# A change to a kernel

A Trainium2 kernel in Tile. Each change is traced through the code before it is run; then its result is given, and at the end why.

## The inputs

From the reference program:

~~~python
D_MODEL = 1024
BATCH = 1
SEQ = 1024
DEPTH = 1
D_MIX = 2 * D_MODEL
CONV_W = D_MIX // 4
CONV_K = 31
RET_W = D_MIX // 4
RET_HEADS = 4
RET_HD = RET_W // RET_HEADS
RET_CHUNK = 128
MLA_W = D_MIX // 2
MLA_HEADS = 8
MLA_V_HD = MLA_W // MLA_HEADS
MLA_NOPE = 128
MLA_ROPE = 64
MLA_Q_RANK = 384
MLA_KV_RANK = 256
ATTN_BLOCK = 128
ROPE_BASE = 10000.0
EPS = 1e-6
OFF_RET = 2 * CONV_W
OFF_QLAT = OFF_RET + 3 * RET_W
OFF_KVLAT = OFF_QLAT + MLA_Q_RANK
OFF_KROPE = OFF_KVLAT + MLA_KV_RANK
OFF_GATE = OFF_KROPE + MLA_ROPE
N_IN = OFF_GATE + D_MIX
SPLIT_POINTS = (OFF_RET, OFF_QLAT, OFF_KVLAT, OFF_KROPE, OFF_GATE)
kernel_name = "hybrid_conv_retention_mla_encoder"
_drawn_inputs = setup_inputs
def setup_inputs(seed: int = 0) -> dict:
    key = jax.random.key(seed)
    ks = jax.random.split(key, 16)
    f32 = jnp.float32
    nrm = lambda k, shape, s: jax.random.normal(k, shape, f32) * s
    base_logit = jnp.log(2.0 ** (5.0 + jnp.arange(RET_HEADS, dtype=f32)) - 1.0)
    return {
        "x": nrm(ks[0], (BATCH, SEQ, D_MODEL), 1.0),
        "norm_g": 1.0 + nrm(ks[1], (DEPTH, D_MODEL), 0.02),
        "w_in": nrm(ks[2], (DEPTH, D_MODEL, N_IN), D_MODEL ** -0.5),
        "conv_dw_w": nrm(ks[3], (DEPTH, CONV_K, CONV_W), CONV_K ** -0.5),
        "conv_dw_b": nrm(ks[4], (DEPTH, CONV_W), 0.02),
        "conv_ln_g": 1.0 + nrm(ks[5], (DEPTH, CONV_W), 0.02),
        "conv_ln_b": nrm(ks[6], (DEPTH, CONV_W), 0.02),
        "ret_decay_logit": base_logit[None, None, :] + nrm(ks[7], (DEPTH, 2, RET_HEADS), 0.1),
        "mla_qa_g": 1.0 + nrm(ks[8], (DEPTH, MLA_Q_RANK), 0.02),
        "mla_w_uq": nrm(ks[9], (DEPTH, MLA_Q_RANK, MLA_HEADS * (MLA_NOPE + MLA_ROPE)), MLA_Q_RANK ** -0.5),
        "mla_kva_g": 1.0 + nrm(ks[10], (DEPTH, MLA_KV_RANK), 0.02),
        "mla_w_ukv": nrm(ks[11], (DEPTH, MLA_KV_RANK, MLA_HEADS * (MLA_NOPE + MLA_V_HD)), MLA_KV_RANK ** -0.5),
        "w_out": nrm(ks[12], (DEPTH, D_MIX, D_MODEL), D_MIX ** -0.5),
        "final_g": 1.0 + nrm(ks[13], (D_MODEL,), 0.02),
    }
def setup_inputs(seed=0):
    import zlib
    import numpy as np
    out = dict(_drawn_inputs(seed))
    spreads = {}
    factors = {'norm_g': 4.117,
     'conv_dw_b': 8.0,
     'conv_ln_g': 8.0,
     'conv_ln_b': 8.0,
     'mla_qa_g': 8.0,
     'mla_kva_g': 8.0,
     'final_g': 2.739}
    for name, (base, spread) in spreads.items():
        noise = np.random.default_rng([zlib.crc32(name.encode()), seed]).standard_normal(out[name].shape)
        drawn = base * np.exp(spread * noise) if base else spread * noise
        out[name] = __import__('jax').numpy.asarray(drawn.astype(out[name].dtype))
    for name, factor in factors.items():
        out[name] = (out[name] * factor).astype(out[name].dtype)
    return out
~~~

## The kernel

This version passes the check below. Parts that the changes do not touch are left out, as marked.

~~~python
from contextlib import ExitStack
import numpy as np
import concourse.bass as bass
import concourse.tile as tile
from concourse import bass_isa, mybir
F32 = mybir.dt.float32
F32R = mybir.dt.float32r
AF = mybir.ActivationFunctionType
ALU = mybir.AluOpType
AX = mybir.AxisListType
ADD, SUB, MUL, MAX = ALU.add, ALU.subtract, ALU.mult, ALU.max
P = 128
S = 1024
D = 1024
KT = D // P
HS = 512
CONV_K = 31
HALO = CONV_K // 2
NC_CONV = 4
RH = 4
C = 128
NCH = S // C
MH = 8
QT = 3
KVT = 2
NG = 16
EPS = 1e-6
KSCALE = 128.0 ** -0.5
SM_SCALE = 192.0 ** -0.5
UW = 256
NU = 21
VH_BUFS = 10
K_BUFS, Q_BUFS = 4, 2
P_BUFS, PT_BUFS = 2, 3
NWA = 5
NYA = 5
LTB = 3
PRO = ["up", "pp", "pp", "pv", "S", "S", "up", "pp"]
MAIN2 = ["pp", "pp"]
BG2 = ["qk", "up", "qk", "up", "qk", "pv"]
T18, T19 = 8, 8
XN = [4, 1, 1, 1, 1, 1, 1, 1]
LASTC = [(0, 0, 256), (1, 0, HS), (0, 256, HS)]
SQD = (7,)
W2_BUFS = 11
NWARM = 12
POOL_SPLIT = range(4, 18)
V_G, V_CW, V_CB, V_LG, V_LB, V_QG, V_KG = 0, 8, 132, 136, 140, 144, 147
NV = 149
def body(tc, xT, x, w_in, w_uqn, w_uqr, w_uk, w_uv, w_out, vecs, decay, final_g,
         t_ret, t_mla, t_idx, t_iota, idm, out):
    nc = tc.nc
    act, dve, pool, pe, sp = nc.scalar, nc.vector, nc.gpsimd, nc.tensor, nc.sync
    def stt(eng, o, a, s, b, op0, op1):
        eng.scalar_tensor_tensor(o, a, s, b, op0=op0, op1=op1)
    def tt(eng, o, a, b, op):
        eng.tensor_tensor(o, a, b, op=op)
    def split_l(eng, lo, src, hi, scale=1.0):
        stt(eng, lo, src, scale, hi.bitcast(F32), MUL, SUB)
    root = ExitStack()
    const = root.enter_context(tc.tile_pool(name="const", bufs=1, side="left"))
    psx = ExitStack()
    psp = [psx.enter_context(tc.tile_pool(name="psum", bufs=1, space=bass.MemoryType.PSUM))]
    PSB = {"qk": 3, "pp": 2, "pv": 1, "up": 2}
    cnt = [0]
    def ps(tag, w=HS):
        cnt[0] += 1
        return psp[0].tile([P, w], F32, name=f"ps{cnt[0]}", tag=tag, bufs=PSB[tag])
    MAIN = ["qk", "pp", "qk", "pp", "qk"]
    BG = ["up", "up", "pv"]
    rr = {"m": 0, "b": 0}
    def ps_main():
        rr["m"] += 1
        return ps(MAIN[rr["m"] % len(MAIN)])
    def ps_bg():
        rr["b"] += 1
        return ps(BG[rr["b"] % len(BG)])
    def mk(pl, shape, dt=F32, tag=None, bufs=None):
        cnt[0] += 1
        kw = {} if bufs is None else {"bufs": bufs}
        return pl.tile(shape, dt, name=f"{tag}{cnt[0]}", tag=tag, **kw)
    r_dram = tc.dram_tile([S], F32, name="r_dram")
    g_dram = [tc.dram_tile([P, S], F32, name=f"g_dram{i}") for i in range(NG)]
    y_dram = [tc.dram_tile([P, S], F32, name=f"y_dram{i}") for i in range(NG)]
    l_dram = [tc.dram_tile([P, S], F32, name=f"l_dram{i}") for i in range(QT + KVT + 1)]
    vec = mk(const, [P, NV], tag="vec")
    rcol = mk(const, [P, KT], tag="rcol")
    eps_c = mk(const, [P, 8], tag="epsc")
    pool.memset(eps_c, -0.5)
    cwh = mk(const, [P, NC_CONV * CONV_K], tag="cwh")
    ones = mk(const, [P, P], tag="ones")
    pool.memset(ones, 1.0)
    def rsqrt_col(o, a, scale, eps):
        pool.tensor_scalar(o, a, scale, eps, op0=MUL, op1=ADD)
        n = o.shape[-1]
        pool.tensor_tensor(o, o, eps_c[:, :n], op=ALU.pow)
    p1x = ExitStack()
    p1 = p1x.enter_context(tc.tile_pool(name="p1", bufs=1, side="left"))
    xH = [mk(p1, [P, S], F32R, tag=f"xH{k}") for k in range(KT)]
    xL = [mk(p1, [P, S], F32R, tag=f"xL{k}") for k in range(KT)]
    rbc = mk(p1, [P, S], tag="rbc")
    r0x = ExitStack()
    r0 = r0x.enter_context(tc.tile_pool(name="r0", bufs=1, side="right"))
    cvx = ExitStack()
    cv = cvx.enter_context(tc.tile_pool(name="cv", bufs=1, side="right"))
    ssx = mk(cv, [P, S], tag="cm")
    def load_x(k, n):
        tf = mk(cv, [P, S + 2 * HALO], tag="hp", bufs=4)[:, :S]
        g = vec[:, V_G + k:V_G + k + 1]
        for i in range(n):
            c = slice(i * S // n, (i + 1) * S // n)
            sp.dma_start(tf[:, c], xT[k * P:(k + 1) * P, c])
            if k == 0 and i == 0:
                pool.dma_start(vec, vecs)
                w0[0][2](0, 1)
            act.activation(xH[k][:, c], tf[:, c], AF.Identity, scale=g)
            split_l(dve, xL[k][:, c], tf[:, c], xH[k][:, c], g)
        xraw.append(tf)
    def sq_x(k):
        tf = xraw[k]
        if k == 0:
            act.activation(ssx, tf, AF.Square)
        else:
            act.activation(tf, tf, AF.Square)
            tt(dve if k in SQD else pool, ssx, ssx, tf, ADD)
    xraw = []
    def load_w(u, g, steps=()):
        hi = mk(p1, [P, 4, UW], F32R, tag="wh", bufs=4)
        lo = mk(p1, [P, 4, UW], F32R, tag="wl", bufs=4)
        t = mk(p1, [P, 4, UW], tag="wraw", bufs=2)
        def piece(a, b):
            sp.dma_start(t[:, a:b], w_in[u, g, :, a:b])
            act.copy(hi[:, a:b], t[:, a:b])
            split_l(dve, lo[:, a:b], t[:, a:b], hi[:, a:b])
        if steps is None:
            return hi, lo, piece
        sp.dma_start(t, w_in[u, g])
        act.copy(hi, t)
        if u in POOL_SPLIT:
            tt(pool, lo, t, hi.bitcast(F32), SUB)
        else:
            split_l(dve, lo, t, hi)
        return hi, lo
    def load_unit(u):
        pr = [load_w(u, 0), load_w(u, 1)]
        return [(pr[k // 4][0][:, k % 4, :], pr[k // 4][1][:, k % 4, :]) for k in range(KT)]
    def mm3(o, sh, sl, mh, ml, first, last, skip=False):
        pe.matmul(o, sh, mh, start=first, stop=False, skip_group_check=skip)
        pe.matmul(o, sh, ml, start=False, stop=False, skip_group_check=skip)
        pe.matmul(o, sl, mh, start=False, stop=last, skip_group_check=skip)
    a_half = {}
    def ev_conv(ci, hp):
        def ev(t, h, o):
            hs = slice(h * HS, (h + 1) * HS)
            if t == 0:
                a = mk(cv, [P, HS], tag="ca", bufs=4)
                dve.tensor_tensor(a, o, rbc[:, hs], op=MUL)
                a_half[ci, h] = a
            else:
                b = mk(cv, [P, HS], tag="cb", bufs=2)
                dve.tensor_tensor(b, o, rbc[:, hs], op=MUL)
                act.activation(b, b, AF.Tanh, scale=0.5)
                stt(dve, hp[:, HALO + h * HS:HALO + (h + 1) * HS], b, 1.0, a_half[ci, h], ADD, MUL)
        return ev
    def ev_gate(gi):
        def ev(t, h, o):
            hs = slice(h * HS, (h + 1) * HS)
            a = mk(p1, [P, HS], tag="ga", bufs=2)
            dve.tensor_tensor(a, o, rbc[:, hs], op=MUL)
            act.activation(a, a, AF.Silu)
            sp.dma_start(g_dram[gi + t][:, hs], a)
        return ev
    gpool = [p1, "ga", 2]
    def ev_gate_t(gi):
        def ev(t, h, o):
            hs = slice(h * HS, (h + 1) * HS)
            a = mk(gpool[0], [P, HS], tag=gpool[1], bufs=gpool[2])
            gpool[:] = gpool[3:] + gpool[:3]
            stt(dve, a, o, 0.5, rbc[:, hs], MUL, MUL)
            act.activation(o, a, AF.Tanh)
            stt(dve, a, o, 1.0, a, ADD, MUL)
            sp.dma_start(g_dram[gi + t][:, hs], a)
        return ev
    bg = []
    def tick(n):
        while n > 0 and bg:
            g = bg.pop(0)
            try:
                next(g)
                n -= 1
                if g in rrobin:
                    bg.append(g)
                else:
                    bg.insert(0, g)
            except StopIteration:
                pass
    rrobin = []
    def drain():
        tick(1 << 30)
    def run_unit(u, w, ev, nxt, per, hook=None):
        res = None
        for t in range(2):
            for h in range(2):
                o = ps(first8.pop(0)) if first8 else ps_main()
                for k in range(KT):
                    if rrobin:
                        tick((k + 1) * per // KT - k * per // KT)
                    wh, wl = w[k]
                    mm3(o, wh[:, t * P:(t + 1) * P], wl[:, t * P:(t + 1) * P],
                        xH[k][:, h * HS:(h + 1) * HS], xL[k][:, h * HS:(h + 1) * HS],
                        k == 0, k == KT - 1)
                if t == 0 and h == 0 and nxt < NU:
                    res = load_unit(nxt)
                ev(t, h, o)
                if not rrobin:
                    tick(per)
                if hook is not None and t == 0 and h == 0:
                    hook()
        return res
# ... lines 220 to 224 left out
    for i in range(NWARM):
        pe.matmul(oz[:, :P], wz, wz, start=True, stop=True)
    w0 = []
    for k in range(KT):
        if k % 4 == 0:
            w0.append(load_w(0, k // 4, None))
        if k == 1:
            w0[0][2](1, 2)
        elif k > 0 and k % 2 == 0:
            w0[k // 4][2](k % 4, k % 4 + 2)
        load_x(k, XN[k])
        wh, wl = w0[k // 4][0][:, k % 4, :], w0[k // 4][1][:, k % 4, :]
        n = S // 4 if XN[k] == 4 else HS
        for h in range(2):
            for c in range(0, HS, n):
                for t in range(2):
                    c0 = h * HS + c
                    mm3(o4[2 * t + h][:, c:c + n], wh[:, t * P:(t + 1) * P], wl[:, t * P:(t + 1) * P],
                        xH[k][:, c0:c0 + n], xL[k][:, c0:c0 + n], k == 0 and c == 0, k == KT - 1, True)
        if k > 0:
            sq_x(k - 1)
    sq_x(KT - 1)
    dve.tensor_scalar(cwh, vec[:, V_CW:V_CB], 0.5, None, op0=MUL)
    wn = load_unit(1)
    hps, accs = [], []
    for i in range(NC_CONV):
        hp = mk(cv, [P, S + 2 * HALO], tag="hp", bufs=4)
        pool.memset(hp[:, :HALO], 0.0)
        pool.memset(hp[:, HALO + S:], 0.0)
        hps.append(hp)
        accs.append(mk(cv, [P, S], tag="acc", bufs=4))
    def row_rsqrt(ss, scale, eps, o, d):
        col = mk(const, [P, KT], tag="rrc", bufs=2)
        c = ps_bg()
        for n in range(KT):
            pe.matmul(c[:, n:n + 1], ss.rearrange("p (q n) -> p n q", n=KT)[:, n, :], ones[:, 0:1], start=True, stop=True)
        dve.tensor_scalar(col, c[:, :KT], scale, eps, op0=MUL, op1=ADD)
        pool.tensor_tensor(col, col, eps_c[:, :KT], op=ALU.pow)
        sp.dma_start(d.rearrange("(p n) -> p n", n=KT), col)
        if o is not None:
            sp.dma_start(o, d.rearrange("(o s) -> o s", o=1).to_broadcast([P, S]))
    row_rsqrt(ssx, 1.0 / D, EPS, rbc, r_dram)
    sp.dma_start(rcol, r_dram.rearrange("(t p) -> p t", p=P))
    dec = mk(const, [P, 8], tag="dec")
    sp.dma_start(dec, decay.to_broadcast([P, 8]))
    lg = mk(const, [P, 8], tag="lg")
    e1 = mk(const, [P, 8], tag="e1")
    e2 = mk(const, [P, 8], tag="e2")
    e3 = mk(const, [P, 8], tag="e3")
    act.activation(e1, dec, AF.Abs)
    act.activation(e1, e1, AF.Exp, scale=-1.0)
    dve.tensor_scalar(e2, e1, 2.0, None, op0=ADD)
    dve.reciprocal(e2, e2)
    dve.tensor_tensor(e1, e1, e2, op=MUL)
    dve.tensor_tensor(e2, e1, e1, op=MUL)
    NT = 9
    dve.memset(e3, 1.0 / (2 * NT + 1))
    for i in range(NT - 1, -1, -1):
        dve.tensor_tensor(e3, e3, e2, op=MUL)
        dve.tensor_scalar(e3, e3, 1.0 / (2 * i + 1), None, op0=ADD)
    dve.tensor_tensor(e3, e3, e1, op=MUL)
    dve.tensor_scalar(dec, dec, 0.0, None, op0=ALU.min)
    stt(dve, lg, e3, -2.0, dec, MUL, ADD)
    cr_dram = tc.dram_tile([S], F32, name="cr_dram")
    cm = mk(cv, [P, S], tag="cm")
    va = mk(cv, [P, S], tag="va")
    def conv_gen(ci):
        hp, acc = hps[ci], accs[ci]
        wv = cwh[:, ci * CONV_K:(ci + 1) * CONV_K]
        dve.tensor_scalar(acc, hp[:, 0:S], wv[:, 0:1], vec[:, V_CB + ci:V_CB + ci + 1], op0=MUL, op1=ADD)
        yield
        for j in range(1, CONV_K):
            stt(dve, acc, hp[:, j:j + S], wv[:, j:j + 1], acc, MUL, ADD)
            yield
        if ci > 0:
            tt(dve, cm, accs[0] if ci == 1 else cm, acc, ADD)
            yield
# ... lines 302 to 337 left out
        wn = run_unit(u, wn, ev_conv(u, hps[u]), u + 1, 3)
# ... lines 339 to 341 left out
        wn = run_unit(u, wn, ev_gate(2 * (u - 4)), u + 1, 4)
    i2 = mk(const, [P, P], tag="i2")
    sp.dma_start(i2, idm[1])
    lss = mk(cv, [P, S], tag="lss")
    lsk = mk(cv, [P, S], tag="lsk")
    def ev_lat(i0):
        def ev(t, h, o):
            i = i0 + t
            hs = slice(h * HS, (h + 1) * HS)
            a = mk(cv, [P, HS], tag="ca", bufs=4)
            tt(dve, a, o, rbc[:, hs], MUL)
            sp.dma_start(l_dram[i][:, hs], a)
            if i < 5:
                dst = lss if i < QT else lsk
                if i in (0, QT):
                    act.activation(dst[:, hs], a, AF.Square)
                else:
                    sq = mk(cv, [P, HS], tag="cb", bufs=2)
                    act.activation(sq, a, AF.Square)
                    tt(pool, dst[:, hs], dst[:, hs], sq, ADD)
        return ev
    for u in range(8, 11):
        wn = run_unit(u, wn, ev_lat(2 * (u - 8)), u + 1, 4)
    lq_dram = tc.dram_tile([S], F32, name="lq_dram")
    lk_dram = tc.dram_tile([S], F32, name="lk_dram")
    for ss, n, d in ((lss, 384.0, lq_dram), (lsk, 256.0, lk_dram)):
        row_rsqrt(ss, 1.0 / n, EPS, None, d)
    def trig(pl, tag):
        c, s_ = mk(pl, [P, S], tag=tag, bufs=2), mk(pl, [P, S], tag=tag, bufs=2)
        sp.dma_start(c, t_ret[0])
        sp.dma_start(s_, t_ret[1])
        tt(pool, c, c, rbc, MUL)
        tt(pool, s_, s_, rbc, MUL)
        return c, s_
    def ev_rope(dst, tr, tmp):
        cosr, sinr = tr
        def ev(t, h, o):
            hs = slice(h * HS, (h + 1) * HS)
            a, b = tmp()
            dve.tensor_tensor(a, o, cosr[:, hs], op=MUL)
            dve.tensor_tensor(b[0:64], o[64:128], sinr[64:128, hs], op=MUL)
            dve.tensor_tensor(b[64:128], o[0:64], sinr[0:64, hs], op=MUL)
            tt(pool, dst[:, t, hs], a, b, ADD)
        return ev
    def run_v(u, w, nxt, vN, per):
        res = None
        for sp2 in range(4):
            o = ps_main()
            for j in range(2):
                st = 2 * sp2 + j
                for k in range(KT):
                    kk_ = j * KT + k
                    if rrobin:
                        tick((kk_ + 1) * per // 16 - kk_ * per // 16)
                    mm3(o[:, j * UW:(j + 1) * UW], xH[k][:, st * P:(st + 1) * P], xL[k][:, st * P:(st + 1) * P],
                        w[k][0], w[k][1], k == 0, k == KT - 1)
            if sp2 == 0 and nxt < NU:
                res = load_unit(nxt)
            for j in range(2):
                st = 2 * sp2 + j
                act.activation(vN[:, st, :], o[:, j * UW:(j + 1) * UW], AF.Identity, scale=rcol[:, st:st + 1])
            if not rrobin:
                tick(per)
        return res
    kT, qT, vN = [None, None], [None, None], [None, None]
    kT[0], qT[0] = mk(r0, [P, 2, S], tag="k0"), mk(r0, [P, 2, S], tag="q0")
    vN[0] = mk(r0, [P, NCH, UW], tag="v0")
    tr0 = trig(cv, "xn")
    tmp0 = lambda: (mk(cv, [P, HS], tag="ca", bufs=4), mk(cv, [P, HS], tag="ca", bufs=4))
    wn = run_unit(11, wn, ev_rope(kT[0], tr0, tmp0), 12, 4)
    wn = run_unit(12, wn, ev_rope(qT[0], tr0, tmp0), 13, 4)
    wn = run_v(13, wn, 14, vN[0], 4)
    wn = run_unit(14, wn, ev_gate_t(8), 15, 6)
    drain()
    cvx.close()
    rtx = ExitStack()
    rt = rtx.enter_context(tc.tile_pool(name="rt", bufs=1, reuse_waits="tile", side="right"))
    kT[1], qT[1] = mk(rt, [P, 2, S], tag="k1"), mk(rt, [P, 2, S], tag="q1")
    vN[1] = mk(rt, [P, NCH, UW], tag="v1")
    tr1 = trig(rt, "b4")
    ident = mk(const, [P, P], tag="ident")
    sp.dma_start(ident, idm[0])
    def w2():
        return mk(rt, [P, HS], tag="w2", bufs=W2_BUFS)
    big = {"n": 0, "tile": None, "t": 0}
    def w2r(h):
        if h < 2:
            return mk(rt, [P, HS], F32R, tag="w2", bufs=W2_BUFS)
        i = big["n"] % 4
        big["n"] += 1
        if i == 0:
            big["t"] = (big["t"] + 1) % 3
            big["tile"] = mk(r0, [P, 2, S], F32R, tag=("v0", "k0", "q0")[big["t"]])
        return big["tile"][:, i // 2, i % 2 * HS:(i % 2 + 1) * HS]
# ... lines 436 to 443 left out
    act.activation(gC, lg, AF.Exp, scale=float(C))
# ... lines 445 to 460 left out
        for hf in range(2):
# ... lines 462 to 495 left out
        for hf in range(2):
# ... lines 497 to 551 left out
    wn = run_unit(15, wn, ev_rope(kT[1], tr1, tmp1), 16, 5)
    wn = run_unit(16, wn, ev_rope(qT[1], tr1, tmp1), 17, 5)
    wn = run_v(17, wn, 18, vN[1], 5)
    rrobin += [ret_gen(2), ret_gen(3)]
    bg += rrobin[1:]
    wn = run_unit(18, wn, ev_gate_t(10), 19, T18)
    wn = run_unit(19, wn, ev_gate_t(12), 20, T19)
    def hook():
        drain()
        rtx.close()
        r0x.close()
        fin = root.enter_context(tc.tile_pool(name="fin", bufs=1, reuse_waits="tile", side="right"))
        la = latx.enter_context(tc.tile_pool(name="la", bufs=1, reuse_waits="tile", side="right"))
        wt = wtx.enter_context(tc.tile_pool(name="wt", bufs=1, reuse_waits="tile", side="right"))
        late.extend([fin, la, wt])
        lx = lxx.enter_context(tc.tile_pool(name="lx", bufs=1, reuse_waits="tile", side="right"))
        late.append(lx)
        gpool[:] = [wt, "xr", 1, wt, "xs", 1]
    late, latx, wtx, lxx = [], ExitStack(), ExitStack(), ExitStack()
    wn = run_unit(20, wn, ev_gate_t(14), 21, 14, hook)
    fin, la, wt, lx = late
    lH = [mk(la, [P, S], F32R, tag=f"lH{i}") for i in range(5)]
    lL = [mk(la, [P, S], F32R, tag=f"lL{i}") for i in range(5)]
    def wload(src, n, w, tag):
        r = mk(wt, [P, HS], tag="wr", bufs=2)[:, :n * w].rearrange("p (n w) -> p n w", n=n)
        hi = mk(wt, [P, n, w], F32R, tag="wh" + tag)
        lo = mk(wt, [P, n, w], F32R, tag="wl" + tag)
        sp.dma_start(r, src)
        act.copy(hi, r)
        split_l(dve, lo, r, hi)
        return hi, lo
    def lw_k(h):
        return wload(w_uk[h], KVT, P, "k")
    def lw_q(h):
        return wload(w_uqn[h], QT, P, "q")
    def lw_r(p):
        return wload(w_uqr[p], QT, P, "r")
    def lw_v(p):
        return wload(w_uv[p], KVT, 256, "v")
    W = {("k", 0): lw_k(0), ("v", 0): lw_v(0)}
    W["r", 0] = lw_r(0)
    W["q", 0] = lw_q(0)
    def half(i):
        return slice(i * HS, (i + 1) * HS)
    def row_bc(pl, tag, d, h):
        t = mk(pl, [P, HS], tag=tag)
        sp.dma_start(t, d[half(h)].rearrange("(o s) -> o s", o=1).to_broadcast([P, HS]))
        return t
    krt, rows = [], {}
    def lat_rows(h):
        rows[1, h] = row_bc(fin, "rb", lk_dram, h)
        rows[0, h] = row_bc(wt, "xh", lq_dram, h)
    def lat(i, h):
        pl, tag, n = LT.pop(0)
        LT.append((pl, tag, n))
        t = mk(pl, [P, HS], tag=tag, bufs=n)
        sp.dma_start(t, l_dram[i][:, half(h)])
        g = vec[:, V_QG + i:V_QG + i + 1]
        tt(dve, t, t, rows[int(i >= QT), h], MUL)
        act.activation(lH[i][:, half(h)], t, AF.Identity, scale=g)
        split_l(dve, lL[i][:, half(h)], t, lH[i][:, half(h)], g)
    LT = [(lx, "lt", LTB)] * LTB + [(fin, "osb", 2), (fin, "g", 2)] * 2
    lat_rows(0)
    for i in range(QT + KVT):
        lat(i, 0)
    for h in range(2):
        t, tk = mk(lx, [P, HS], tag="kr", bufs=2), mk(fin, [P, HS], tag="g" if h else "osb", bufs=2)
        sp.dma_start(t, l_dram[5][:, half(h)])
        sp.dma_start(tk, t_mla[2][:, half(h)])
        tt(pool, t, t, tk, MUL)
        krt.append(t)
    p1x.close()
    psx.close()
    psp[0] = root.enter_context(tc.tile_pool(name="psa", bufs=1, space=bass.MemoryType.PSUM, reuse_waits="tile"))
# ... lines 626 to 628 left out
    at = atx.enter_context(tc.tile_pool(name="at", bufs=1, reuse_waits="tile", side="left"))
# ... lines 630 to 632 left out
    PRO_ = list(PRO)
    def sc(tag, bufs, dt=F32):
        return mk(at, [P, HS], dt, tag=tag, bufs=bufs)
    def g_kr():
        for h in range(2):
            o = ps_up()
            pe.matmul(o, i2, krt[h], start=True, stop=True)
            act.copy(K2[0:64, half(h)], o[0:64])
            act.copy(K3[64:128, half(h)], o[64:128])
            split_l(dve, K2[64:128, half(h)], o[64:128], K3[64:128, half(h)])
            split_l(dve, K3[0:64, half(h)], o[0:64], K2[0:64, half(h)])
    def ps_up():
        tag = PRO_.pop(0) if PRO_ else "up"
        return ps(tag, 2 * HS)[:, :HS] if tag == "S" else ps(tag)
    def up3(w, lat, n, hf):
        o = ps_up()
        for k in range(n):
            mm3(o, w[0][:, k, :], w[1][:, k, :], lH[lat + k][:, half(hf)], lL[lat + k][:, half(hf)], k == 0, k == n - 1)
        return o
    def g_k(h, hf):
        o = up3(W["k", h], QT, KVT, hf)
        hi, lo = sc("kH", K_BUFS, F32R), sc("kL", K_BUFS, F32R)
        act.copy(hi, o)
        split_l(dve, lo, o, hi)
        kk[h, hf] = hi, lo
    def g_q(h, hf):
        o = up3(W["q", h], 0, QT, hf)
        hi, lo = sc("qH", Q_BUFS, F32R), sc("qL", Q_BUFS, F32R)
        act.activation(hi, o, AF.Identity, scale=SM_SCALE)
        split_l(dve, lo, o, hi, SM_SCALE)
        qq[h, hf] = hi, lo
    rst = {}
    def g_r(p, hf):
        o = up3(W["r", p], 0, QT, hf)
        xr = mk(wt, [P, HS], tag="xr")
        xs = mk(wt, [P, HS], tag="xs")
        cs = [mk(wt, [P, HS], tag=g) for g in ("cosm", "sinm")]
        for i in range(2):
            sp.dma_start(cs[i], t_mla[i][:, half(hf)])
        act.copy(xr, o)
        for q in range(4):
            s0 = (q ^ 1) * 32
            sp.dma_start(xs[q * 32:(q + 1) * 32], xr[s0:s0 + 32])
        rst[p, hf] = xr, xs, cs
    def g_r2(p, hf):
        xr, xs, cs = rst.pop((p, hf))
        tt(pool, xr, xr, cs[0], MUL)
        tt(pool, xs, xs, cs[1], MUL)
        tt(pool, xr, xr, xs, ADD)
        xh = mk(wt, [P, HS], F32R, tag="xh")
        act.copy(xh, xr)
        a, b = sc("QA", 2, F32R), sc("QB", 3, F32R)
        split_l(dve, a[0:64], xr[0:64], xh[0:64])
        split_l(dve, b[0:64], xr[64:128], xh[64:128])
        act.copy(a[64:128], xh[0:64].bitcast(F32))
        act.copy(b[64:128], xh[64:128].bitcast(F32))
        q2[2 * p, hf], q2[2 * p + 1, hf] = a, b
    def g_v(p, i):
        wh, wl = W["v", p]
        o = ps_up()
        for j in range(2):
            st = 2 * i + j
            for k in range(KVT):
                ss = slice(st * P, (st + 1) * P)
                mm3(o[:, j * 256:(j + 1) * 256], lH[QT + k][:, ss], lL[QT + k][:, ss], wh[:, k, :], wl[:, k, :],
                    k == 0, k == KVT - 1)
        for j in range(2):
            kt = 2 * i + j
            oj = o[:, j * 256:(j + 1) * 256]
            hi = mk(at, [P, 256], F32R, tag="vH", bufs=VH_BUFS)
            lo = mk(at, [P, 256], F32R, tag="vL", bufs=VH_BUFS)
            act.copy(hi, oj)
            split_l(dve, lo, oj, hi)
            vv[p, kt] = hi, lo
    class Unit:
        def __init__(self, u):
            self.h, self.qh = u // 2, u % 2
            self.rs = mk(at, [P, 4], tag="rs", bufs=2)
            self.p = []
            self.PT = [None, None]
        def qk(self, i):
            t, j = i // 2, i % 2
            if j == 0:
                self.S = ps("S", 2 * HS)
            kh, kl = kk[self.h, j]
            qh, ql = qq[self.h, self.qh]
            Q2 = q2[self.h, self.qh]
            ts = slice(t * P, (t + 1) * P)
            o = self.S[:, half(j)]
            pe.matmul(o, qh[:, ts], kh, start=True, stop=False)
            pe.matmul(o, qh[:, ts], kl, start=False, stop=False)
            pe.matmul(o, ql[:, ts], kh, start=False, stop=False)
            pe.matmul(o, Q2[:, ts], K2[:, half(j)], start=False, stop=False)
            pe.matmul(o, Q2[:, ts], K3[:, half(j)], start=False, stop=True)
            if j == 1:
                nm = mk(at, [P, 1], tag="nm", bufs=4)
                dve.tensor_reduce(nm, self.S, axis=AX.X, op=MAX, negate=True)
                p = mk(at, [P, S], tag="P", bufs=P_BUFS)
                act.activation(p, self.S, AF.Exp, bias=nm, accum_out=self.rs[:, t:t + 1])
                self.p.append(p)
        def tr(self, t, j):
            if t == 0:
                self.PT[j] = [mk(at, [P, 4, HS], F32R, tag=g, bufs=PT_BUFS) for g in ("PH", "PL")]
            ph, pl = (v[:, :, t * P:(t + 1) * P] for v in self.PT[j])
            o = ps("pp")
            for c in range(4):
                pe.transpose(o[:, c * P:(c + 1) * P], self.p[t][:, (4 * j + c) * P:(4 * j + c + 1) * P], ident)
            o = o.rearrange("p (c q) -> p c q", c=4)
            act.copy(ph, o)
            split_l(dve, pl, o, ph)
        def norm(self):
            i = self.h * 2 + self.qh
            self.g = mk(fin, [P, HS], tag="g", bufs=2)
            sp.dma_start(self.g, g_dram[8 + self.h][:, half(self.qh)])
            dve.reciprocal(self.rs, self.rs)
            d = tc.dram_tile([HS], F32, name=f"rs_dram{i}")
            sp.dma_start(d.rearrange("(t p) -> p t", p=P), self.rs)
            rb = mk(fin, [P, HS], tag="rb", bufs=1)
            sp.dma_start(rb, d.rearrange("(o s) -> o s", o=1).to_broadcast([P, HS]))
            tt(pool, self.g, self.g, rb, MUL)
        def pvs(self, q):
            if q == 0:
                self.pv = ps("pv")
            p, c = self.h // 2, (self.h % 2) * P
            ph, pl = self.PT[q // 2]
            for i in range(2 * q, 2 * q + 2):
                vh, vl = vv[p, i]
                mm3(self.pv, vh[:, c:c + P], vl[:, c:c + P], ph[:, i % 4], pl[:, i % 4], i == 0, i == 7)
        def fin(self):
            o = mk(fin, [P, HS], tag="osb", bufs=2)
            tt(dve, o, self.pv, self.g, MUL)
            sp.dma_start(y_dram[8 + self.h][:, half(self.qh)], o)
    tail = ExitStack()
    tail.enter_context(tc.manual_schedule(engines={mybir.EngineType.PE}))
    lat_rows(1)
    g_r(0, 0)
    g_k(0, 0)
    g_v(0, 0)
    g_v(0, 1)
    lat(3, 1)
    lat(4, 1)
    g_r2(0, 0)
    g_kr()
    g_q(0, 0)
    g_k(0, 1)
    for i in range(QT):
        lat(i, 1)
    lxx.close()
    def ld(kind, i, f):
        return lambda: W.update({(kind, i): f(i)})
    def slot_plan(u):
        p, r = u // 4, u % 4
        a, b = 2 * p, 2 * p + 1
        last = p == MH // 2 - 1
        if r == 0:
            d = {0: [lambda: g_q(a, 1)], 1: [lambda: g_k(b, 0)], 2: [ld("q", b, lw_q)],
                 6: [lambda: g_v(p, 1)], 7: [lambda: g_v(p, 2)]}
            if not last:
                d[3] = [ld("r", p + 1, lw_r)]
            if p == 0:
                d[0].insert(0, ld("k", b, lw_k))
                d[1].insert(0, lambda: g_r(0, 1))
                d[3] = [lambda: g_r2(0, 1)] + d[3]
                d[6] = [lambda: g_v(0, 2)]
                d[7] = [lambda: g_v(0, 3)]
            return d
        if r == 1:
            d = {0: [lambda: g_v(p, 3)], 1: [lambda: g_q(b, 0)], 6: [lambda: g_k(b, 1)]}
            if p == 0:
                del d[0]
            if not last:
                d[2] = [ld("v", p + 1, lw_v)]
                d[7] = [lambda: g_r(p + 1, 0)]
            return d
        if r == 2:
            d = {0: [lambda: g_q(b, 1)]}
            if not last:
                d[0].append(ld("k", a + 2, lw_k))
                d[1] = [lambda: g_r2(p + 1, 0)]
                d[2] = [ld("q", a + 2, lw_q)]
                d[6] = [lambda: g_k(a + 2, 0)]
                d[7] = [lambda: g_k(a + 2, 1)]
            return d
        if last:
            return {}
        return {0: [ld("k", b + 2, lw_k), lambda: g_r(p + 1, 1)], 1: [lambda: g_q(a + 2, 0)],
                3: [lambda: g_r2(p + 1, 1)], 6: [lambda: g_v(p + 1, 0)]}
    fg_y = {}
    NUN = 2 * MH
    def wo_mm(st, k, c, a=0, b=HS):
        yh, yl = fg_y[st // 4, k]
        ss = slice((st % 4) * P, (st % 4 + 1) * P)
        cs = slice(c * HS + a, c * HS + b)
        mm3(ob[st % 4][c][:, a:b], yh[:, ss], yl[:, ss], woH[k][:, cs], woL[k][:, cs], k == 0, k == NG - 1, st == 7)
    prev = None
    for u in range(NUN):
        cur = Unit(u)
        plan = slot_plan(u)
        if u == NUN - 2:
            for f in plan.pop(0):
                f()
            wtx.close()
            latx.close()
            pax = ExitStack()
            pa = pax.enter_context(tc.tile_pool(name="pa", bufs=1, reuse_waits="tile", side="right"))
            woH = [mk(pa, [P, D], F32R, tag=f"woH{k}") for k in range(NWA)]
            woL = [mk(pa, [P, D], F32R, tag=f"woL{k}") for k in range(NWA)]
            rp = [pa, 1, 1]
            def wo_load(k):
                t = mk(rp[0], [P, D], tag="wor", bufs=rp[1])
                sp.dma_start(t, w_out[k * P:(k + 1) * P, :])
                act.copy(woH[k], t)
                split_l(dve, woL[k], t, woH[k])
            def y_load(hf, k):
                if rp[0] is not pa and k % 2:
                    t = mk(fin, [P, HS], tag="g", bufs=2)
                else:
                    t = mk(rp[0], [P, HS], tag="yr", bufs=rp[2])
                pool_ = pa if k % 8 < NYA else rp[0]
                hi = mk(pool_, [P, HS], F32R, tag=f"yh{k % 8}")
                lo = mk(pool_, [P, HS], F32R, tag=f"yl{k % 8}")
                sp.dma_start(t, y_dram[k][:, half(hf)])
                act.copy(hi, t)
                split_l(dve, lo, t, hi)
                fg_y[hf, k] = hi, lo
            plan = {3 + k: [lambda k=k: wo_load(k), lambda k=k: y_load(0, k)] for k in range(NWA)}
        if u == NUN - 1:
            ob = [None, None, None, [None, ps("up")]]
            plan = {i: [lambda k=k: wo_mm(3, k, 1)] for k, i in enumerate((0, 1, 6, 7, 7))}
            plan[7].append(lambda: wo_mm(3, 3, 1))
        for i in range(8):
            cur.qk(i)
            q = (i - 3) % 8
            if i >= 3:
                cur.tr(q // 2, q % 2)
            elif prev:
                prev.tr(q // 2, q % 2)
            if prev and i == 0:
                prev.norm()
            if prev and 2 <= i < 6:
                prev.pvs(i - 2)
            if prev and i == 5:
                prev.fin()
            for f in plan.get(i, []):
                f()
        prev = cur
    SB = [("S",), ("S",), ("pp", "pp"), ("pv", "up")]
    def bank_pair(i):
        if i < 2:
            o = ps("S", 2 * HS)
            return [o[:, half(c)] for c in range(2)]
        return [ps(a) for a in SB[i]]
    prev.norm()
    prev.tr(2, 1)
    ob[0] = bank_pair(0)
    for k in range(NWA):
        for c in range(2):
            wo_mm(0, k, c)
    prev.tr(3, 0)
    prev.tr(3, 1)
    ob[1] = bank_pair(1)
    for k in range(NWA):
        for c in range(2):
            wo_mm(1, k, c)
    for q in range(4):
        prev.pvs(q)
    prev.fin()
    atx.close()
    pb = root.enter_context(tc.tile_pool(name="pb", bufs=1, reuse_waits="tile", side="left"))
    rp[:] = [pb, 2, 2]
    woH += [mk(pb, [P, D], F32R, tag=f"woH{k}") for k in range(NWA, NG)]
    woL += [mk(pb, [P, D], F32R, tag=f"woL{k}") for k in range(NWA, NG)]
    fg = mk(pb, [P, D], tag="fg")
    for k in range(NWA, 8):
        wo_load(k)
        y_load(0, k)
    ob[2] = bank_pair(2)
    for k in range(NWA):
        for c in range(2):
            wo_mm(2, k, c)
    ob[3][0] = ps("pv")
    for k in range(NWA):
        wo_mm(3, k, 0)
    for k in range(NWA, 8):
        for st in range(4):
            for c in range(2):
# ... lines 919 to 972 left out
def _tables():
    f = np.float32
    pos = np.arange(S, dtype=f)
    def cs(dim):
        inv = (f(1.0) / (f(10000.0) ** (np.arange(0, dim, 2, dtype=f) / f(dim)))).astype(f)
        ang = (pos[:, None] * inv[None, :]).astype(f)
        ang = np.concatenate([ang, ang], axis=-1)
        return np.cos(ang).astype(f), np.sin(ang).astype(f)
# ... lines 981 to 985 left out
    ss = s * sg
# ... lines 987 to 995 left out
    e2 = np.tile(np.eye(64, dtype=f), (2, 2))
    idm = np.stack([eye, e2])
# ... lines 998 to 1015 left out
    def pt(v):
        return np.ascontiguousarray(v.reshape(-1, 128).T)
    def kp(v, w):
        return v.reshape(-1, P, v.shape[1] // w, w).transpose(2, 1, 0, 3)
# ... lines 1020 to 1025 left out
    t_ret, t_mla, t_idx, t_iota, idm = _tables()
    res = dict(
        xT=x.T, x=x, w_in=a["w_in"][0][:, _cols()].reshape(2, 4, P, NU, UW).transpose(3, 0, 2, 1, 4),
        w_uqn=kp(uq[:, :, :128].reshape(384, 1024), P), w_uqr=kp(uq[:, :, 128:].reshape(384, 512), P),
        w_uk=kp(ukv[:, :, :128].reshape(256, 1024), P), w_uv=kp(ukv[:, :, 128:].reshape(256, 1024), 256),
# ... lines 1031 to 1034 left out
def kernel(**inputs):
# ... lines 1036 to 1040 left out
    for name, v in arrays.items():
        feeds[f"in_{name}_dram"] = v
        args[name] = nc.dram_tensor(f"in_{name}_dram", v.shape, mybir.dt.from_np(v.dtype), kind="ExternalInput").ap()
    o = nc.dram_tensor("out_0_dram", (S, D), F32, kind="ExternalOutput").ap()
# ... lines 1045 to 1049 left out
~~~

## The check

Each version is built for the chip and then run in the instruction-level simulator with its race detector on. The run must end, and the outputs must be finite and agree with the reference within bounds. A version can fail by a data race, a semaphore race, a deadlock, NaN or inf, wrong values, a read of memory that it has not written, or a refusal by the build. The simulator fills memory that was never written with NaN and refuses most reads of bytes that still belong to an earlier tile. Tile gives a tile its slot at its first write; tiles of one tag take their slots in the order in which the code first writes them, while other ready work may be reordered; a deadlock over slots is found when the kernel is built.

## Change 1, to the kernel above

~~~diff
--- before.py
+++ after.py
@@ -41,10 +41,9 @@
 T18, T19 = 8, 8
 XN = [4, 1, 1, 1, 1, 1, 1, 1]
 LASTC = [(0, 0, 256), (1, 0, HS), (0, 256, HS)]
-SQD = (7,)
 W2_BUFS = 11
 NWARM = 12
-POOL_SPLIT = range(4, 18)
+MAN = {mybir.EngineType.Activation, mybir.EngineType.DVE, mybir.EngineType.SP}
 V_G, V_CW, V_CB, V_LG, V_LB, V_QG, V_KG = 0, 8, 132, 136, 140, 144, 147
 NV = 149
 def body(tc, xT, x, w_in, w_uqn, w_uqr, w_uk, w_uv, w_out, vecs, decay, final_g,
@@ -105,7 +104,7 @@
     cv = cvx.enter_context(tc.tile_pool(name="cv", bufs=1, side="right"))
     ssx = mk(cv, [P, S], tag="cm")
     def load_x(k, n):
-        tf = mk(cv, [P, S + 2 * HALO], tag="hp", bufs=4)[:, :S]
+        tf = mk(cv, [P, S + 2 * HALO], tag="hp", bufs=4)[:, :S] if k < 4 else mk(cv, [P, S], tag="acc", bufs=4)
         g = vec[:, V_G + k:V_G + k + 1]
         for i in range(n):
             c = slice(i * S // n, (i + 1) * S // n)
@@ -122,7 +121,7 @@
             act.activation(ssx, tf, AF.Square)
         else:
             act.activation(tf, tf, AF.Square)
-            tt(dve if k in SQD else pool, ssx, ssx, tf, ADD)
+            tt(dve, ssx, ssx, tf, ADD)
     xraw = []
     def load_w(u, g, steps=()):
         hi = mk(p1, [P, 4, UW], F32R, tag="wh", bufs=4)
@@ -136,10 +135,7 @@
             return hi, lo, piece
         sp.dma_start(t, w_in[u, g])
         act.copy(hi, t)
-        if u in POOL_SPLIT:
-            tt(pool, lo, t, hi.bitcast(F32), SUB)
-        else:
-            split_l(dve, lo, t, hi)
+        split_l(dve, lo, t, hi)
         return hi, lo
     def load_unit(u):
         pr = [load_w(u, 0), load_w(u, 1)]
@@ -241,9 +237,8 @@
                     c0 = h * HS + c
                     mm3(o4[2 * t + h][:, c:c + n], wh[:, t * P:(t + 1) * P], wl[:, t * P:(t + 1) * P],
                         xH[k][:, c0:c0 + n], xL[k][:, c0:c0 + n], k == 0 and c == 0, k == KT - 1, True)
-        if k > 0:
-            sq_x(k - 1)
-    sq_x(KT - 1)
+    for k in range(KT):
+        sq_x(k)
     dve.tensor_scalar(cwh, vec[:, V_CW:V_CB], 0.5, None, op0=MUL)
     wn = load_unit(1)
     hps, accs = [], []
@@ -253,18 +248,23 @@
         pool.memset(hp[:, HALO + S:], 0.0)
         hps.append(hp)
         accs.append(mk(cv, [P, S], tag="acc", bufs=4))
-    def row_rsqrt(ss, scale, eps, o, d):
-        col = mk(const, [P, KT], tag="rrc", bufs=2)
+    def row_rsqrt(ss, scale, eps, o, d, col=None):
+        if col is None:
+            col = mk(const, [P, KT], tag="rrc", bufs=2)
         c = ps_bg()
         for n in range(KT):
-            pe.matmul(c[:, n:n + 1], ss.rearrange("p (q n) -> p n q", n=KT)[:, n, :], ones[:, 0:1], start=True, stop=True)
+            pe.matmul(c[:, n:n + 1], ss[:, n * P:(n + 1) * P], ones[:, 0:1], start=True, stop=True)
         dve.tensor_scalar(col, c[:, :KT], scale, eps, op0=MUL, op1=ADD)
         pool.tensor_tensor(col, col, eps_c[:, :KT], op=ALU.pow)
-        sp.dma_start(d.rearrange("(p n) -> p n", n=KT), col)
+        pe.transpose(c[:KT, P:2 * P], col, ident)
+        row = mk(cv, [P, HS], tag="cb", bufs=2)[:KT, :P]
+        act.copy(row, c[:KT, P:2 * P])
+        sp.dma_start(d.rearrange("(n p) -> n p", p=P), row)
         if o is not None:
             sp.dma_start(o, d.rearrange("(o s) -> o s", o=1).to_broadcast([P, S]))
-    row_rsqrt(ssx, 1.0 / D, EPS, rbc, r_dram)
-    sp.dma_start(rcol, r_dram.rearrange("(t p) -> p t", p=P))
+    ident = mk(const, [P, P], tag="ident")
+    sp.dma_start(ident, idm[0])
+    row_rsqrt(ssx, 1.0 / D, EPS, rbc, r_dram, rcol)
     dec = mk(const, [P, 8], tag="dec")
     sp.dma_start(dec, decay.to_broadcast([P, 8]))
     lg = mk(const, [P, 8], tag="lg")
@@ -361,7 +361,7 @@
                     tt(pool, dst[:, hs], dst[:, hs], sq, ADD)
         return ev
     for u in range(8, 11):
-        wn = run_unit(u, wn, ev_lat(2 * (u - 8)), u + 1, 4)
+        wn = run_unit(u, wn, ev_lat(2 * (u - 8)), u + 1, 2)
     lq_dram = tc.dram_tile([S], F32, name="lq_dram")
     lk_dram = tc.dram_tile([S], F32, name="lk_dram")
     for ss, n, d in ((lss, 384.0, lq_dram), (lsk, 256.0, lk_dram)):
@@ -408,9 +408,9 @@
     vN[0] = mk(r0, [P, NCH, UW], tag="v0")
     tr0 = trig(cv, "xn")
     tmp0 = lambda: (mk(cv, [P, HS], tag="ca", bufs=4), mk(cv, [P, HS], tag="ca", bufs=4))
-    wn = run_unit(11, wn, ev_rope(kT[0], tr0, tmp0), 12, 4)
-    wn = run_unit(12, wn, ev_rope(qT[0], tr0, tmp0), 13, 4)
-    wn = run_v(13, wn, 14, vN[0], 4)
+    wn = run_unit(11, wn, ev_rope(kT[0], tr0, tmp0), 12, 3)
+    wn = run_unit(12, wn, ev_rope(qT[0], tr0, tmp0), 13, 3)
+    wn = run_v(13, wn, 14, vN[0], 3)
     wn = run_unit(14, wn, ev_gate_t(8), 15, 6)
     drain()
     cvx.close()
@@ -419,8 +419,6 @@
     kT[1], qT[1] = mk(rt, [P, 2, S], tag="k1"), mk(rt, [P, 2, S], tag="q1")
     vN[1] = mk(rt, [P, NCH, UW], tag="v1")
     tr1 = trig(rt, "b4")
-    ident = mk(const, [P, P], tag="ident")
-    sp.dma_start(ident, idm[0])
     def w2():
         return mk(rt, [P, HS], tag="w2", bufs=W2_BUFS)
     big = {"n": 0, "tile": None, "t": 0}
@@ -572,25 +570,24 @@
     fin, la, wt, lx = late
     lH = [mk(la, [P, S], F32R, tag=f"lH{i}") for i in range(5)]
     lL = [mk(la, [P, S], F32R, tag=f"lL{i}") for i in range(5)]
-    def wload(src, n, w, tag):
+    WSRC = {"k": (w_uk, KVT, P), "q": (w_uqn, QT, P), "r": (w_uqr, QT, P), "v": (w_uv, KVT, 256)}
+    W, WR = {}, {}
+    def w_dma(tag, i):
+        src, n, w = WSRC[tag]
         r = mk(wt, [P, HS], tag="wr", bufs=2)[:, :n * w].rearrange("p (n w) -> p n w", n=n)
+        sp.dma_start(r, src[i])
+        WR[tag, i] = r
+    def w_cv(tag, i):
+        src, n, w = WSRC[tag]
+        r = WR.pop((tag, i))
         hi = mk(wt, [P, n, w], F32R, tag="wh" + tag)
         lo = mk(wt, [P, n, w], F32R, tag="wl" + tag)
-        sp.dma_start(r, src)
         act.copy(hi, r)
         split_l(dve, lo, r, hi)
-        return hi, lo
-    def lw_k(h):
-        return wload(w_uk[h], KVT, P, "k")
-    def lw_q(h):
-        return wload(w_uqn[h], QT, P, "q")
-    def lw_r(p):
-        return wload(w_uqr[p], QT, P, "r")
-    def lw_v(p):
-        return wload(w_uv[p], KVT, 256, "v")
-    W = {("k", 0): lw_k(0), ("v", 0): lw_v(0)}
-    W["r", 0] = lw_r(0)
-    W["q", 0] = lw_q(0)
+        W[tag, i] = hi, lo
+    for t_ in "kvrq":
+        w_dma(t_, 0)
+        w_cv(t_, 0)
     def half(i):
         return slice(i * HS, (i + 1) * HS)
     def row_bc(pl, tag, d, h):
@@ -727,9 +724,11 @@
             if j == 1:
                 nm = mk(at, [P, 1], tag="nm", bufs=4)
                 dve.tensor_reduce(nm, self.S, axis=AX.X, op=MAX, negate=True)
-                p = mk(at, [P, S], tag="P", bufs=P_BUFS)
-                act.activation(p, self.S, AF.Exp, bias=nm, accum_out=self.rs[:, t:t + 1])
-                self.p.append(p)
+                self.nm = nm
+        def ex(self, t):
+            p = mk(at, [P, S], tag="P", bufs=P_BUFS)
+            act.activation(p, self.S, AF.Exp, bias=self.nm, accum_out=self.rs[:, t:t + 1])
+            self.p.append(p)
         def tr(self, t, j):
             if t == 0:
                 self.PT[j] = [mk(at, [P, 4, HS], F32R, tag=g, bufs=PT_BUFS) for g in ("PH", "PL")]
@@ -740,15 +739,19 @@
             o = o.rearrange("p (c q) -> p c q", c=4)
             act.copy(ph, o)
             split_l(dve, pl, o, ph)
-        def norm(self):
-            i = self.h * 2 + self.qh
+        def rec(self):
             self.g = mk(fin, [P, HS], tag="g", bufs=2)
             sp.dma_start(self.g, g_dram[8 + self.h][:, half(self.qh)])
             dve.reciprocal(self.rs, self.rs)
-            d = tc.dram_tile([HS], F32, name=f"rs_dram{i}")
-            sp.dma_start(d.rearrange("(t p) -> p t", p=P), self.rs)
+        def norm(self):
+            d = tc.dram_tile([HS], F32, name=f"rs_dram{self.h * 2 + self.qh}")
+            c = ps("pp")
+            pe.transpose(c[:4, :P], self.rs, ident)
+            row = mk(at, [4, P], tag="rr", bufs=1)
+            act.copy(row, c[:4, :P])
+            pool.dma_start(d.rearrange("(t p) -> t p", p=P), row)
             rb = mk(fin, [P, HS], tag="rb", bufs=1)
-            sp.dma_start(rb, d.rearrange("(o s) -> o s", o=1).to_broadcast([P, HS]))
+            pool.dma_start(rb, d.rearrange("(o s) -> o s", o=1).to_broadcast([P, HS]))
             tt(pool, self.g, self.g, rb, MUL)
         def pvs(self, q):
             if q == 0:
@@ -764,59 +767,56 @@
             sp.dma_start(y_dram[8 + self.h][:, half(self.qh)], o)
     tail = ExitStack()
     tail.enter_context(tc.manual_schedule(engines={mybir.EngineType.PE}))
+    inner = ExitStack()
+    if MAN:
+        inner.enter_context(tc.manual_schedule(engines=MAN))
+    g_kr()
+    w_dma("k", 1)
     lat_rows(1)
-    g_r(0, 0)
     g_k(0, 0)
     g_v(0, 0)
+    lat(3, 1)
     g_v(0, 1)
-    lat(3, 1)
     lat(4, 1)
-    g_r2(0, 0)
-    g_kr()
+    g_r(0, 0)
     g_q(0, 0)
     g_k(0, 1)
+    w_cv("k", 1)
+    w_dma("q", 1)
+    g_r2(0, 0)
     for i in range(QT):
         lat(i, 1)
     lxx.close()
-    def ld(kind, i, f):
-        return lambda: W.update({(kind, i): f(i)})
     def slot_plan(u):
         p, r = u // 4, u % 4
         a, b = 2 * p, 2 * p + 1
-        last = p == MH // 2 - 1
+        more = p < MH // 2 - 1
+        D_ = lambda t, i: [lambda: w_dma(t, i)]
+        C_ = lambda t, i: [lambda: w_cv(t, i)]
         if r == 0:
-            d = {0: [lambda: g_q(a, 1)], 1: [lambda: g_k(b, 0)], 2: [ld("q", b, lw_q)],
-                 6: [lambda: g_v(p, 1)], 7: [lambda: g_v(p, 2)]}
-            if not last:
-                d[3] = [ld("r", p + 1, lw_r)]
             if p == 0:
-                d[0].insert(0, ld("k", b, lw_k))
-                d[1].insert(0, lambda: g_r(0, 1))
-                d[3] = [lambda: g_r2(0, 1)] + d[3]
-                d[6] = [lambda: g_v(0, 2)]
-                d[7] = [lambda: g_v(0, 3)]
+                d = {0: [lambda: g_q(a, 1)], 1: [lambda: g_r(0, 1)], 2: [lambda: g_v(0, 2)], 3: [lambda: g_v(0, 3)],
+                     4: [lambda: g_k(b, 0)] + C_("q", b), 6: [lambda: g_r2(0, 1)]}
+            else:
+                d = {0: [lambda: g_q(a, 1)], 1: [lambda: g_k(b, 0)], 4: C_("q", b), 6: [lambda: g_v(p, 1)],
+                     7: [lambda: g_v(p, 2)]}
+            if more:
+                d[5] = D_("r", p + 1)
             return d
         if r == 1:
-            d = {0: [lambda: g_v(p, 3)], 1: [lambda: g_q(b, 0)], 6: [lambda: g_k(b, 1)]}
-            if p == 0:
-                del d[0]
-            if not last:
-                d[2] = [ld("v", p + 1, lw_v)]
-                d[7] = [lambda: g_r(p + 1, 0)]
+            d = {1: [lambda: g_q(b, 0)], 6: [lambda: g_k(b, 1)]}
+            if p:
+                d[0] = [lambda: g_v(p, 3)]
+            if more:
+                d.update({2: C_("r", p + 1), 3: D_("v", p + 1), 5: D_("k", a + 2), 7: [lambda: g_r(p + 1, 0)]})
             return d
+        if not more:
+            return {0: [lambda: g_q(b, 1)]} if r == 2 else {}
         if r == 2:
-            d = {0: [lambda: g_q(b, 1)]}
-            if not last:
-                d[0].append(ld("k", a + 2, lw_k))
-                d[1] = [lambda: g_r2(p + 1, 0)]
-                d[2] = [ld("q", a + 2, lw_q)]
-                d[6] = [lambda: g_k(a + 2, 0)]
-                d[7] = [lambda: g_k(a + 2, 1)]
-            return d
-        if last:
-            return {}
-        return {0: [ld("k", b + 2, lw_k), lambda: g_r(p + 1, 1)], 1: [lambda: g_q(a + 2, 0)],
-                3: [lambda: g_r2(p + 1, 1)], 6: [lambda: g_v(p + 1, 0)]}
+            return {0: [lambda: g_q(b, 1)], 2: C_("v", p + 1), 3: D_("q", a + 2), 4: C_("k", a + 2), 5: D_("k", b + 2),
+                    6: C_("q", a + 2) + [lambda: g_r2(p + 1, 0), lambda: g_k(a + 2, 0)], 7: [lambda: g_k(a + 2, 1)]}
+        return {0: [lambda: g_r(p + 1, 1)], 1: [lambda: g_q(a + 2, 0)], 2: C_("k", b + 2), 3: D_("q", b + 2),
+                6: [lambda: g_r2(p + 1, 1), lambda: g_v(p + 1, 0)]}
     fg_y = {}
     NUN = 2 * MH
     def wo_mm(st, k, c, a=0, b=HS):
@@ -838,37 +838,58 @@
             woH = [mk(pa, [P, D], F32R, tag=f"woH{k}") for k in range(NWA)]
             woL = [mk(pa, [P, D], F32R, tag=f"woL{k}") for k in range(NWA)]
             rp = [pa, 1, 1]
-            def wo_load(k):
+            def wo_dma(k):
                 t = mk(rp[0], [P, D], tag="wor", bufs=rp[1])
                 sp.dma_start(t, w_out[k * P:(k + 1) * P, :])
+                return t
+            def wo_cv(k, t):
                 act.copy(woH[k], t)
                 split_l(dve, woL[k], t, woH[k])
-            def y_load(hf, k):
+            def y_dma(hf, k):
                 if rp[0] is not pa and k % 2:
                     t = mk(fin, [P, HS], tag="g", bufs=2)
                 else:
                     t = mk(rp[0], [P, HS], tag="yr", bufs=rp[2])
+                sp.dma_start(t, y_dram[k][:, half(hf)])
+                return t
+            def y_cv(hf, k, t):
                 pool_ = pa if k % 8 < NYA else rp[0]
                 hi = mk(pool_, [P, HS], F32R, tag=f"yh{k % 8}")
                 lo = mk(pool_, [P, HS], F32R, tag=f"yl{k % 8}")
-                sp.dma_start(t, y_dram[k][:, half(hf)])
                 act.copy(hi, t)
                 split_l(dve, lo, t, hi)
                 fg_y[hf, k] = hi, lo
-            plan = {3 + k: [lambda k=k: wo_load(k), lambda k=k: y_load(0, k)] for k in range(NWA)}
+            def wo_load(k):
+                wo_cv(k, wo_dma(k))
+            def y_load(hf, k):
+                y_cv(hf, k, y_dma(hf, k))
+            raw = {}
+            def dma_k(k):
+                raw[k] = wo_dma(k), y_dma(0, k)
+            def cv_k(k):
+                w_, y_ = raw.pop(k)
+                wo_cv(k, w_)
+                y_cv(0, k, y_)
+            plan = {1: [lambda: dma_k(0)]}
+            for k in range(NWA):
+                plan[3 + k] = [lambda k=k: cv_k(k)] + ([lambda k=k: dma_k(k + 1)] if k < NWA - 1 else [])
         if u == NUN - 1:
             ob = [None, None, None, [None, ps("up")]]
             plan = {i: [lambda k=k: wo_mm(3, k, 1)] for k, i in enumerate((0, 1, 6, 7, 7))}
             plan[7].append(lambda: wo_mm(3, 3, 1))
         for i in range(8):
             cur.qk(i)
+            if prev and i == 0:
+                prev.rec()
+            if prev and i == 1:
+                prev.norm()
             q = (i - 3) % 8
             if i >= 3:
                 cur.tr(q // 2, q % 2)
             elif prev:
                 prev.tr(q // 2, q % 2)
-            if prev and i == 0:
-                prev.norm()
+            if i % 2:
+                cur.ex(i // 2)
             if prev and 2 <= i < 6:
                 prev.pvs(i - 2)
             if prev and i == 5:
@@ -882,8 +903,9 @@
             o = ps("S", 2 * HS)
             return [o[:, half(c)] for c in range(2)]
         return [ps(a) for a in SB[i]]
+    prev.rec()
+    prev.tr(2, 1)
     prev.norm()
-    prev.tr(2, 1)
     ob[0] = bank_pair(0)
     for k in range(NWA):
         for c in range(2):
@@ -897,6 +919,7 @@
     for q in range(4):
         prev.pvs(q)
     prev.fin()
+    inner.close()
     atx.close()
     pb = root.enter_context(tc.tile_pool(name="pb", bufs=1, reuse_waits="tile", side="left"))
     rp[:] = [pb, 2, 2]
~~~

### Trace

1. Hunks in diff order.
 - Constants: `SQD` and `POOL_SPLIT` go; `MAN` names Activation, DVE and SP.
 - `load_x`: x blocks 4 to 7 move from tag `hp` to tag `acc`.
 - `sq_x`: the adds go to DVE, and all squares come after the x loop.
 - `load_w`: the low part is always made by `split_l` on DVE.
 - `row_rsqrt`: contiguous columns, PE transpose into `c[:KT, P:2 * P]`, row through tag `cb`; `ident` moves up; `rcol` is filled directly.
 - Tick counts fall for units 8 to 13.
 - Weight loading splits into `w_dma` and `w_cv` (tag `wr`, 2 slots).
 - `Unit`: `ex` splits from `qk`; `rec` and `norm` split; new tag `rr`, one extra `pp` bank in `norm`, DMAs on the Pool queue.
 - Prologue: a manual schedule over `MAN`, and a new order.
 - `slot_plan` is rebuilt; unit 14's loads split; `inner.close()` is added.

2. x blocks. Blocks 0..3 take the four `hp` slots and 4..7 the four `acc` slots. `sq_x(0)` writes `ssx`, then k = 1..7 add on DVE. The later `hps` and `accs` tiles reuse slots whose last readers, the squares and adds, are earlier in the code. Both tags keep their size. Closed by `for k in range(KT): sq_x(k)`, which stands before those allocations.

3. `row_rsqrt`. Does the new layout match `rcol`? The matmul with `ss[:, n*P:(n+1)*P]` stationary and a ones column gives `c[p, n]` = column sum at s = n*128 + p. That equals the former `"(t p) -> p t"` of `rcol`. The transpose gives row n, element p, in partitions 0..7, and `"(n p) -> n p"` stores it at n*128 + p. Columns 0..7 and 128..255 share one 2 KiB bank. The transpose may clear written-bits there, but the Trainium skill (PSUM) says only bits are cleared, not data, and nothing accumulates after it. The transpose also waits for `col`, hence for the DVE read of `c`. `ident` has its DMA just before the first call. The row goes PSUM to ACT to SBUF to DMA, all legal paths. Closed.

4. Ticks. Whatever the lower ticks leave over, `drain()` still stands before `cvx.close()`. The bodies of the post-convolution generator are left out, so no count over its tags is made.

5. Prologue PSUM. `PRO` gives, in the new order: `g_kr` up and pp, `g_k(0,0)` pp, `g_v` pv and S, `g_r` S, `g_q` up, `g_k(0,1)` pp. The second use of `up` waits for the evacuation of `g_kr`'s first half, which is earlier on ACT and DVE. The eighth, `pp`, waits for the evacuation of `g_kr`'s second half, earlier too. No cycle arises there.

6. Tag `wr`. Initially k, v, r, q pass in pairs of DMA and conversion. Then `w_dma("k", 1)` is held until `w_cv("k", 1)`, and `w_dma("q", 1)` follows. At most two are live: in unit 0, q is converted at i = 4 and r loaded at i = 5; in unit 1, r is converted at 2, v loaded at 3 and k loaded at 5, so v and k are live together. In unit 2, v is converted at 2, q loaded at 3, k converted at 4, the next k loaded at 5, q converted at 6; two at most. Closed for this tag.

7. Tag `xh` in pool `wt`, one slot (no `bufs` is given, and the pool has `bufs=1`). It has two kinds of tenants: `rows[0, h] = row_bc(wt, "xh", lq_dram, h)` and, in `g_r2`, `xh = mk(wt, [P, HS], F32R, tag="xh")`. In what order do they come now? `lat_rows(1)` writes `rows[0, 1]` by an SP DMA. `rows[0, 0]` ended with `lat(0..2, 0)`, before, so this write proceeds. Next in that slot is the `xh` of `g_r2(0, 0)`, first written by `act.copy(xh, xr)`.
 That copy needs every reader of `rows[0, 1]` to be done. In `lat`, `tt(dve, t, t, rows[int(i >= QT), h], MUL)` picks `rows[0, 1]` for i = 0, 1, 2 with h = 1. The early `lat(3, 1)` and `lat(4, 1)` read `rows[1, 1]` instead. The three readers stand in `for i in range(QT): lat(i, 1)`, directly after `g_r2(0, 0)`.

8. Can DVE reach those three multiplies first? `inner.enter_context(tc.manual_schedule(engines=MAN))` is already entered, and DVE is in `MAN`, so DVE takes its work in written order. Ahead of `lat(0, 1)` on DVE stand `split_l(dve, a[0:64], xr[0:64], xh[0:64])` and the split for `b`. Both read `xh`.
 The chain is: DVE's split waits for ACT's `act.copy(xh, xr)`; that copy waits for the slot held by `rows[0, 1]`; the slot waits for `lat(0, 1)`, `lat(1, 1)`, `lat(2, 1)` on DVE; those stand behind the split. It is a closed circle. The Trainium skill (PSUM) calls the VectorE queue strict FIFO, so nothing at run time passes the split either.

9. Did the version before have the same order without the circle? It also wrote `g_r2(0, 0)` before the `lat(i, 1)` loop, but only PE was under `manual_schedule`. With DVE and ACT free, the three multiplies were ready and could be taken ahead of the waiting copy and splits, releasing `xh`. PE's written order did not close a circle: `g_kr`, `g_q(0, 0)` and `g_k(0, 1)` do not read `QA` or `QB`. Adding DVE to the manual set is what binds the order. The moved `g_r2(0, 0)` is later than it was but still ahead of the loop.

10. Could another line free the slot? `lxx.close()` concerns pool `lx`, and `wtx.close()` comes in unit 14. `xh` gets no second buffer anywhere in the printed lines, and the hunks leave `lat_rows` untouched. Moving only ACT's work would not help, since the blocked multiplies are DVE's.

11. Remaining places. `ex` after `tr`: at odd i, `self.S` and `self.nm` are from the same t, and the first transpose of a unit at i = 3 reads `p[0]`, written by `ex(0)` at i = 1. `norm` transposes `self.rs` [128, 4] to [4, 128], matching `"(t p) -> t p"`, after `rec` takes the reciprocal. At i = 0, `prev.rec()` follows `prev.ex(3)` from i = 7. Unit 14's `raw` entries are loaded one step before conversion. These close.

12. Weighing: the circle on `xh` is met in the prologue of the attention part, on every schedule that keeps DVE's written order, and the build resolves slots before anything runs. No other printed fault precedes it. The forecast is a deadlock over the single `xh` slot, found at the build.

Verdict before the run: it deadlocks (chance of passing: 4 in 100).

### Result

The version deadlocked.

~~~text
DeadlockException: Deadlock detected!
Tile xh623_4475 (needed by I-4476, InstTensorCopy from kernel.py::680) is waiting for a slot of tag 'xh' of pool 'wt' (bufs=1); all of that tag's slots are held by xh593_4355.
If the tiles on a line above must be live at the same time, raise bufs= for their tag or give some of them another tag.
  line 1068, in kernel: with tile.TileContext(nc, schedule_with_timeline_sim=True) as tc:
~~~

## Trying a fix

Steps 7 and 8 found this fault: `xh623_4475` is the tile of `g_r2(0, 0)` and I-4476 its `act.copy(xh, xr)`; `xh593_4355`, holding the one slot of `xh` in `wt`, is `rows[0, 1]`. The repair must put its three DVE readers ahead of `g_r2(0, 0)`.

~~~diff
--- before.py
+++ after.py
@@ -784,7 +784,7 @@
     w_cv("k", 1)
     w_dma("q", 1)
-    g_r2(0, 0)
     for i in range(QT):
         lat(i, 1)
+    g_r2(0, 0)
     lxx.close()
     def slot_plan(u):
~~~

The three multiplies need only `rows[0, 1]` and `lt` slots whose earlier readers are done, so `xh` is free before the copy asks for it. `q2` is still filled before unit 0, and `g_r(0, 1)` still follows the readers of `xr` and `xs`. Counts over `wr`, `P`, `PH`, `QA`, `QB`, `kH`, `qH` and `vH` close in written order. The remaining risks are the left-out lines and the new `rr` tile's space; a pass is likely. Chance of passing: 81 in 100.

The patched version passed the check.

The run confirms that, with the readers of `rows[0, 1]` first, the build finds no deadlock and the check passes; the patched version was not run on a chip. The patch cures the fault and keeps the change. It gives up only the place of `g_r2(0, 0)` ahead of the three `lat(i, 1)` calls in the written order. A second buffer for `xh` is another place to mend, with its space untested, so "must" in the sentence before the patch was too strict. That `rr` fits was tested only with the rest.

## Why change 1 failed

On a manual engine the code's order is fixed, so no instruction there may wait, directly or through other engines, for a slot whose release needs an instruction that stands later on that engine. The rule comes from `manual_schedule` together with a tag whose slots are all held, here the one slot of `xh`. Before the change only PE was manual: ACT and DVE could take the calls of `lat(i, 1)` ahead of the copy and the splits, although the code wrote `g_r2(0, 0)` first.

On a chip. The build stops while the instructions are being ordered, so no program exists and nothing reaches a chip.

The trace in hindsight. Steps 7 and 8 decided the case. Step 11 is false in one detail: "loaded one step before conversion" fails for k = 0, since `plan = {1: [lambda: dma_k(0)]}` loads at 1 and `plan[3 + k]` converts at 3, two steps; it holds for k = 1 to 4. Step 5 relied on the bank counts after `psx.close()`, which are left out, and step 4 left the background generator's tags uncounted. The run of the patched version shows that no remaining place fails this check.

To carry over. When an engine is added to a manual schedule, take each tile that must wait for a slot of its tag, whatever the number of slots, and check that no use of the tile that holds the slot stands, in that engine's written order, behind an instruction that needs the later tile, directly or through other engines. A tag with one slot shared by two kinds of tile is the first place to look.
